# Ordering of the PEER top-k routing on VectorE with the score copies on ScalarE, for a two-layer hybrid kernel that interleaves dense passes with expert slots

A Trainium2 kernel in raw Bass, reviewed for correctness before it was run.

## The reference

~~~python
import jax, jax.numpy as jnp
from jax import lax
import numpy as np
D_MODEL = 1024
BATCH = 1
SEQ = 512
DEPTH = 2
ATT_WIDTH = D_MODEL // 2
ATT_HEADS = 8
HEAD_DIM = ATT_WIDTH // ATT_HEADS
Q_BLOCK = 128
GMLP_WIDTH = D_MODEL // 4
GMLP_GROUPS = 4
GMLP_GROUP_DIM = GMLP_WIDTH // GMLP_GROUPS
CHUNK = 128
CONV_WIDTH = D_MODEL // 4
CONV_GROUPS = 4
CONV_K = 3
MIX_WIDTH = ATT_WIDTH + GMLP_WIDTH + CONV_WIDTH
SPLIT_SIZES = (ATT_WIDTH, ATT_WIDTH, ATT_WIDTH, ATT_HEADS,
               GMLP_WIDTH, GMLP_WIDTH,
               CONV_WIDTH, CONV_WIDTH, CONV_WIDTH)
IN_COLS = sum(SPLIT_SIZES)
PEER_HEADS = 8
N_KEYS = 128
N_EXPERTS = N_KEYS * N_KEYS
PEER_TOPK = 16
D_KEY = 256
D_HALF = D_KEY // 2
PEER_CHUNK = 128
EPS = 1e-6
kernel_name = "hybrid_fox_gmlp_conv_peer"
def rmsnorm(x, g):
    x32 = x.astype(jnp.float32)
    y = x32 * lax.rsqrt(jnp.mean(x32 * x32, axis=-1, keepdims=True) + EPS)
    return (y * g.astype(jnp.float32)).astype(x.dtype)
def forgetting_attention(q, k, v, cum_logf):
    Bn, S, H, dh = q.shape
    nq = S // Q_BLOCK
    scale = dh ** -0.5
    kh = k.transpose(0, 2, 1, 3)
    vh = v.transpose(0, 2, 1, 3)
    Fk = cum_logf.transpose(0, 2, 1)
    qb = q.reshape(Bn, nq, Q_BLOCK, H, dh).transpose(1, 0, 3, 2, 4)
    Fq = Fk.reshape(Bn, H, nq, Q_BLOCK).transpose(2, 0, 1, 3)
    key_pos = jnp.arange(S)
    def block(args):
        q_blk, fq_blk, i = args
        q_pos = i * Q_BLOCK + jnp.arange(Q_BLOCK)
        logits = jnp.einsum('bhqd,bhkd->bhqk', q_blk, kh).astype(jnp.float32) * scale
        logits = logits + fq_blk[..., :, None] - Fk[..., None, :]
        mask = key_pos[None, :] <= q_pos[:, None]
        logits = jnp.where(mask, logits, -1e30)
        p = jax.nn.softmax(logits, axis=-1).astype(vh.dtype)
        return jnp.einsum('bhqk,bhkd->bhqd', p, vh)
    out = lax.map(block, (qb, Fq, jnp.arange(nq)))
    return out.transpose(1, 0, 3, 2, 4).reshape(Bn, S, H * dh)
def chunked_gmlp(zu, zv, sgu_g, w_spatial, b_spatial):
    Bn, S, _ = zu.shape
    u = jax.nn.gelu(zu)
    v = jax.nn.gelu(zv).reshape(Bn, S, GMLP_GROUPS, GMLP_GROUP_DIM)
    v = rmsnorm(v, sgu_g.reshape(GMLP_GROUPS, GMLP_GROUP_DIM))
    v = v.reshape(Bn, S // CHUNK, CHUNK, GMLP_GROUPS, GMLP_GROUP_DIM)
    tril = jnp.tril(jnp.ones((CHUNK, CHUNK), dtype=bool))
    w = jnp.where(tril[None], w_spatial, jnp.zeros_like(w_spatial))
    mixed = jnp.einsum('gts,bcsgd->bctgd', w, v) + b_spatial.T[:, :, None]
    return u * mixed.reshape(Bn, S, GMLP_WIDTH)
def causal_shift(x, n):
    return jnp.pad(x, ((0, 0), (n, 0), (0, 0)))[:, :x.shape[1], :]
def short_gated_conv(h_in, gate_b, gate_c, conv_w):
    z = gate_c * h_in
    y = conv_w[0] * causal_shift(z, 2) + conv_w[1] * causal_shift(z, 1) + conv_w[2] * z
    return gate_b * y
def peer_ffn(h, w_query, sub_keys, expert_u, expert_v):
    Bn, S, D = h.shape
    T = Bn * S
    ht = h.reshape(T, D)
    q = (ht @ w_query).reshape(T, PEER_HEADS, D_KEY)
    s1 = jnp.einsum('thd,kd->thk', q[..., :D_HALF], sub_keys[0]).astype(jnp.float32)
    s2 = jnp.einsum('thd,kd->thk', q[..., D_HALF:], sub_keys[1]).astype(jnp.float32)
    v1, i1 = lax.top_k(s1, PEER_TOPK)
    v2, i2 = lax.top_k(s2, PEER_TOPK)
    cand = (v1[..., :, None] + v2[..., None, :]).reshape(T, PEER_HEADS, PEER_TOPK * PEER_TOPK)
    sc, ci = lax.top_k(cand, PEER_TOPK)
    e_idx = (jnp.take_along_axis(i1, ci // PEER_TOPK, axis=-1) * N_KEYS
             + jnp.take_along_axis(i2, ci % PEER_TOPK, axis=-1))
    gate = jax.nn.softmax(sc, axis=-1).astype(h.dtype)
    nc = T // PEER_CHUNK
    def chunk(args):
        xc, ec, gc = args
        a = jnp.einsum('chkd,cd->chk', expert_u[ec], xc)
        w = jax.nn.gelu(a) * gc
        return jnp.einsum('chk,chkd->cd', w, expert_v[ec])
    out = lax.map(chunk, (ht.reshape(nc, PEER_CHUNK, D),
                          e_idx.reshape(nc, PEER_CHUNK, PEER_HEADS, PEER_TOPK),
                          gate.reshape(nc, PEER_CHUNK, PEER_HEADS, PEER_TOPK)))
    return out.reshape(Bn, S, D)
def setup_inputs(seed: int = 0) -> dict:
    key = jax.random.key(seed)
    ks = jax.random.split(key, 16)
    f32 = jnp.float32
    nrm = lambda k, shp: jax.random.normal(k, shp, dtype=f32)
    return {
        "x": nrm(ks[0], (BATCH, SEQ, D_MODEL)),
        "norm1_g": 1.0 + 0.05 * nrm(ks[1], (DEPTH, D_MODEL)),
        "w_in": nrm(ks[2], (DEPTH, D_MODEL, IN_COLS)) * D_MODEL ** -0.5,
        "b_forget": 3.0 + 0.5 * nrm(ks[3], (DEPTH, ATT_HEADS)),
        "sgu_norm_g": 1.0 + 0.05 * nrm(ks[4], (DEPTH, GMLP_WIDTH)),
        "w_spatial": nrm(ks[5], (DEPTH, GMLP_GROUPS, CHUNK, CHUNK)) * CHUNK ** -0.5,
        "b_spatial": 1.0 + 0.1 * nrm(ks[6], (DEPTH, GMLP_GROUPS, CHUNK)),
        "conv_w": nrm(ks[7], (DEPTH, CONV_K, CONV_WIDTH)) * CONV_K ** -0.5,
        "mix_norm_g": 1.0 + 0.05 * nrm(ks[8], (DEPTH, MIX_WIDTH)),
        "w_out": nrm(ks[9], (DEPTH, MIX_WIDTH, D_MODEL)) * MIX_WIDTH ** -0.5,
        "norm2_g": 1.0 + 0.05 * nrm(ks[10], (DEPTH, D_MODEL)),
        "w_query": nrm(ks[11], (DEPTH, D_MODEL, PEER_HEADS * D_KEY)) * D_MODEL ** -0.5,
        "sub_keys": nrm(ks[12], (DEPTH, 2, N_KEYS, D_HALF)) * D_HALF ** -0.5,
        "expert_u": nrm(ks[13], (DEPTH, N_EXPERTS, D_MODEL)) * D_MODEL ** -0.5,
        "expert_v": nrm(ks[14], (DEPTH, N_EXPERTS, D_MODEL)) * PEER_HEADS ** -0.5,
        "final_g": 1.0 + 0.05 * nrm(ks[15], (D_MODEL,)),
    }
def reference(x, norm1_g, w_in, b_forget, sgu_norm_g, w_spatial, b_spatial, conv_w,
              mix_norm_g, w_out, norm2_g, w_query, sub_keys, expert_u, expert_v, final_g):
    Bn, S, _ = x.shape
    split_at = [int(s) for s in np.cumsum(SPLIT_SIZES)[:-1]]
    for l in range(DEPTH):
        h = rmsnorm(x, norm1_g[l])
        z = h @ w_in[l]
        zq, zk, zv, zf, gu, gv, c_in, c_b, c_c = jnp.split(z, split_at, axis=-1)
        logf = jax.nn.log_sigmoid((zf + b_forget[l]).astype(jnp.float32))
        cum_logf = jnp.cumsum(logf, axis=1)
        shp = (Bn, S, ATT_HEADS, HEAD_DIM)
        o_att = forgetting_attention(zq.reshape(shp), zk.reshape(shp), zv.reshape(shp), cum_logf)
        o_gmlp = chunked_gmlp(gu, gv, sgu_norm_g[l], w_spatial[l], b_spatial[l])
        o_conv = short_gated_conv(c_in, c_b, c_c, conv_w[l])
        g = mix_norm_g[l]
        mixed = jnp.concatenate([
            rmsnorm(o_att, g[:ATT_WIDTH]),
            rmsnorm(o_gmlp, g[ATT_WIDTH:ATT_WIDTH + GMLP_WIDTH]),
            rmsnorm(o_conv, g[ATT_WIDTH + GMLP_WIDTH:]),
        ], axis=-1)
        x = x + mixed @ w_out[l]
        h2 = rmsnorm(x, norm2_g[l])
        x = x + peer_ffn(h2, w_query[l], sub_keys[l], expert_u[l], expert_v[l])
    return rmsnorm(x, final_g)
_drawn_inputs = setup_inputs
def setup_inputs(seed=0):
    import zlib
    import numpy as np
    out = dict(_drawn_inputs(seed))
    spreads = {}
    factors = {}
    for name, (base, spread) in spreads.items():
        noise = np.random.default_rng([zlib.crc32(name.encode()), seed]).standard_normal(out[name].shape)
        drawn = base * np.exp(spread * noise) if base else spread * noise
        out[name] = __import__('jax').numpy.asarray(drawn.astype(out[name].dtype))
    for name, factor in factors.items():
        out[name] = (out[name] * factor).astype(out[name].dtype)
    return out
~~~

## The kernel before

This version read memory that it had not written, or went out of bounds:

~~~text
RuntimeError: Attempt to read data for sbuf tensor scores (id: 18) accessed memory that's uninitialized
~~~

Parts that the change does not touch are left out, as marked.

~~~python
from contextlib import ExitStack
import concourse.bass as bass
from concourse import mybir
ALU = mybir.AluOpType
ACT = mybir.ActivationFunctionType
AX = mybir.AxisListType
F32 = mybir.dt.float32
BF16 = mybir.dt.bfloat16
U32 = mybir.dt.uint32
P = 128
HALF = P // 2
EPS = 1e-6
NEG = -3.0e38
MASKED = -1e30
COLS = 256
NBUF = 8
UNITBUF = 4
RING = 4
GROUP = 1
BODY = 8
ACT_LAG, DVE_LAG, POOL_LAG = 5, 5, 10
ADD_AT = 4
NORM_STEPS = 12
P_STEP, PV_STEP, OUT_STEP, AT_STEP, ATT_TAIL = 2, 4, 5, 6, 7
def trunk_kernel(nc, x_d, norm1_g, w_in, b_forget, sgu_g, w_spatial, b_spatial, conv_w, mix_g, w_out,
                 norm2_g, w_query, sub_keys, uv, final_g, out_d):
    L = norm1_g.shape[0]
    T, D = x_d.shape
    TILES = T // P
    DC = D // P
    H = b_forget.shape[1]
    AW = D // 2
    DH = AW // H
    GW = sgu_g.shape[1]
    GG = w_spatial.shape[2]
    GD = GW // GG
    CW = conv_w.shape[3] * P
    CC = CW // P
    AC = AW // P
    GC = GW // P
    KEYS = sub_keys.shape[3]
    NE = uv.shape[0] // L
    PH = w_query.shape[3] // 2 // P
    UNITS = 2 * PH
    K = 16
    SLOTS = PH * K
    HC = 2
    CHUNKS = PH // HC
    CS = HC * K
    SCALE = float(DH) ** -0.5
    O_Q, O_K, O_V = 0, AW, 2 * AW
    O_F = 3 * AW
    O_G = O_F + H
    O_C = O_G + 2 * GW
    runs = [[0], [1], list(range(2, TILES))], [list(range(a, a + 2)) for a in range(0, TILES, 2)]
    passes = [(l, tiles) for l in range(L) for tiles in runs[min(l, 1)]]
    NP = len(passes)
    MT = max(len(tiles) for _, tiles in passes)
    first_seq = [sum(len(tiles) for _, tiles in passes[:p]) for p in range(NP + 1)]
    tile_of = [t for _, tiles in passes for t in tiles]
    def opens_layer(p):
        return p == 0 or passes[p - 1][0] != passes[p][0]
    def closes_layer(p):
        return p == NP - 1 or passes[p + 1][0] != passes[p][0]
    IN = (("G", 0), ("G", 1), ("CC", 0), ("CI", 0), ("CB", 0), ("V", 0), ("V", 1),
          ("Q", 0), ("Q", 1), ("K", 0), ("K", 1))
    N_OUT = D // COLS
    NQ = UNITS * P // COLS
    units = list(IN) + [("O", f) for f in range(N_OUT)] + [("QY", c) for c in range(NQ)]
    NU = len(units)
    OUT_PARTS = {"OC": (2, AC + GC, DC), "OG": (1, AC, AC + GC), "OA": (0, 0, AC)}
    def turns(p):
        nt = len(passes[p][1])
        order = [("T1", i, f) for i in range(nt) for f in range(2)] + [("ZF",)] + list(IN) + [("GM",), ("CS",), ("GT",)]
        for s in range(nt * H + ATT_TAIL):
            order += [("S", s)] if s < nt * H else []
            order += [("P", s - P_STEP)] if P_STEP <= s < nt * H + P_STEP else []
            order += [("AT", s // H - 1)] if s >= H and s % H == AT_STEP else []
        order += [(n, f) for f in range(N_OUT) for n in OUT_PARTS]
        order += [("T2", i, f) for i in range(nt) for f in range(2)]
        order += [("QY", 0)]
        for c in range(1, NQ):
            order += [("QY", c), ("SC", c - 1)]
        return order + [("SC", NQ - 1)]
    place, at = {}, 0
    for p in range(NP):
        for key in turns(p):
            place[p, key] = at
            at += 1
    def turn(p, *key):
        return place[p, key]
    def unit_steps(nt):
        return 5 if nt > 1 else 3
    def out_steps(nt, name):
        return nt + 1 if name == "OA" else 1
    QUERY_AT = 2
    def tail_steps(nt):
        return 3
    def steps_to_queries(p):
        nt = len(passes[p][1])
        return (2 * NORM_STEPS + 4 * nt + nt + len(IN) * unit_steps(nt) + 4 + 3 * (nt * H + ATT_TAIL)
                + N_OUT * sum(out_steps(nt, name) for name in OUT_PARTS))
    def pass_steps(p):
        nt = len(passes[p][1])
        return steps_to_queries(p) + NQ * unit_steps(nt) + tail_steps(nt)
    OPEN = steps_to_queries(0) + QUERY_AT * unit_steps(len(passes[0][1])) + 3
    def slots_of(p):
        return len(passes[p][1]) * SLOTS
    def first_slot(p):
        return first_seq[p] * SLOTS
    NSLOTS = first_slot(NP)
    def pace(p):
        if p == 0:
            return 0, 20
        if p == 1:
            return 20, 20 + (first_slot(2) - 40) * 3 // 5 if len(passes[1][1]) == 1 else first_slot(1) - 20
        if p == 2 and len(passes[1][1]) == 1:
            return pace(1)[1], first_slot(2) - 20
        return first_slot(p - 1), first_slot(p) - 20
    step_table = []
    def steps_done(n):
        total = 0
        for p in range(NP):
            a, b = pace(p)
            lo = OPEN if p == 0 else 0
            total += lo + (pass_steps(p) - lo) * min(max(n + 1 - a, 0), b - a) // (b - a)
        return total + max(n + 1 - first_slot(NP - 1), 0)
    def due(n):
        return steps_done(n) if n >= 0 else OPEN
    def route_at(r):
        seq = r // CHUNKS
        if seq in first_seq and r % CHUNKS == 0:
            return CS * r - 18, 2
        return CS * (r - 1), 1
    def routes(n):
        return [r for r in range(1, NSLOTS // CS) if 0 <= n - route_at(r)[0] < -(-26 // route_at(r)[1])]
    def exp_slot(r):
        a, n = route_at(r)
        return a + 15 // n + 1
    def chunk_no(seq, c):
        return CHUNKS * seq + c
    ctx = ExitStack()
    with ctx:
        def sb(name, shape, dt=F32):
            return ctx.enter_context(nc.sbuf_tensor(name, shape, dt))
        def sem(name):
            return ctx.enter_context(nc.semaphore(name))
        banks = [ctx.enter_context(nc.psum_tensor(f"bank{n}", [P, 512], F32)) for n in range(RING)]
        heads = [ctx.enter_context(nc.psum_tensor(f"heads{n}", [P, 512], F32)) for n in range(2)]
        acc = [ctx.enter_context(nc.psum_tensor(f"acc{n}", [P, 512], F32)) for n in range(2)]
        x = sb("x", [P, TILES, D])
        arena = sb("arena", [P, NBUF, 2 * D])
        diag = sb("diag", [P, NBUF, HALF])
        wring = [sb(f"unit{n}", [P, DC, COLS]) for n in range(UNITBUF)]
        wf = sb("wf", [P, DC, H])
        hT = sb("hT", [P, DC, MT * P])
        mixC = sb("mixC", [P, CC, MT * P])
        h_nat = sb("h_nat", [P, 3, D])
        gain = sb("gain", [P, D])
        scores = sb("scores", [P, 2, UNITS, KEYS])
        kT = sb("kT", [P, AC, T])
        v_nat = sb("v_nat", [P, TILES, AW])
        qT = sb("qT", [P, AC, MT * P])
        ug = sb("ug", [P, MT, 2 * GW])
        Frow = sb("Frow", [H, T])
        region = sb("region", [P, 2576])
        junk16 = sb("junk16", [P, 512], BF16)
        onehot = sb("onehot", [P, CS * K])
        small = sb("small", [P, 320])
        ident = sb("ident", [P, P])
        identc = sb("identc", [P, HALF])
        ident16 = sb("ident16", [P, P], BF16)
        causal = sb("causal", [P, P], BF16)
        drs = sb("drs", [P, MT, P])
        keysT = sb("keysT", [P, 2, KEYS])
        wsp = sb("wsp", [P, GG, P])
        sgu_b = sb("sgu_b", [P, GW])
        g1 = sb("g1", [P, L, DC])
        bsp = sb("bsp", [P, L, GG])
        mixg = sb("mixg", [P, L, DC])
        cw = sb("cw", [P, L, 3, CC])
        bf = sb("bf", [H, L])
        ones = sb("ones", [P, 2])
        carry = sb("carry", [P, CC, 2])
        iota = sb("iota", [P, K])
        gate = sb("gate", [P, 2, SLOTS])
        eidx = sb("eidx", [P, 2, SLOTS], U32)
        dots = sb("dots", [P, BODY])
        gelu = sb("gelu", [P, BODY])
        wts = sb("wts", [P, BODY])
        stat = sb("stat", [P, 112])
        neghalf = sb("neghalf", [P, 16])
        def cut(region, at, shape):
            n = 1
            for s in shape:
                n *= s
# ... lines 197 to 320 left out
        def _(sp):
            def load_unit(p, name, f):
                l, n = passes[p][0], unit_no(p, name, f)
                if n >= UNITBUF:
                    m = turn(*last_reader((n - UNITBUF) // NU, (n - UNITBUF) % NU))
# ... lines 326 to 334 left out
            def load_forget(p):
                if p:
                    m = turn(p - 1, "ZF")
                    sp.wait_ge(full[m % RING], m // RING + 1)
                sp.dma_start(wf[:], w_in[passes[p][0], :, :, O_F:O_F + H]).then_inc(s_wf, 16)
            def load_layer(p):
                l = passes[p][0]
                if p:
                    for key in (("GM",), ("SC", NQ - 1)):
                        m = turn(p - 1, *key)
                        sp.wait_ge(full[m % RING], m // RING + 1)
# ... lines 346 to 351 left out
            def load_x(t):
                sp.dma_start(x[:, t, :], x_d[t * P:(t + 1) * P, :]).then_inc(s_xin[t], 16)
            for t in passes[0][1]:
                load_x(t)
            sp.dma_start(g1[:], norm1_g.rearrange("l (c p) -> p l c", p=P), allow_slow_non_contiguous=True).then_inc(s_const, 16)
# ... lines 357 to 360 left out
            for p in range(NP):
                load_forget(p)
                for k, (name, f) in enumerate(units):
                    load_unit(p, name, f)
                    if k == UNITBUF - 1:
                        if opens_layer(p):
                            load_layer(p)
                        if p == 0:
                            for t in range(TILES):
                                if t not in passes[0][1]:
                                    load_x(t)
            sp.wait_ge(s_h, first_seq[NP])
# ... lines 373 to 379 left out
        def _(pool):
# ... lines 381 to 403 left out
            def dense(p):
                l, tiles = passes[p]
                nt = len(tiles)
                if opens_layer(p):
                    pool.wait_ge(s_layer, 16 * 3 * (l + 1))
# ... lines 409 to 431 left out
            def last_norms(p):
                for t in range(TILES):
                    if t not in passes[p][1]:
                        yield from final(t)
            work, count = all_steps(dense, last_norms), [0]
# ... lines 437 to 448 left out
            advance(work, 10 ** 6, count)
            for t in passes[NP - 1][1]:
                advance(final(t), 10 ** 6, count)
        @block.scalar
        def _(act):
# ... lines 454 to 477 left out
            def dense(p):
                l, tiles = passes[p]
                nt, t0, q0 = len(tiles), tiles[0], first_seq[p]
                N = nt * P
                for i, t in enumerate(tiles):
                    if l == 0:
                        act.wait_ge(s_xin[t], 16)
# ... lines 485 to 503 left out
                            two = slice(2 * f, 2 * f + 2)
                            if name == "G":
                                copy_out(ug[:, 0:nt, cols], p, "G", f, func=ACT.Gelu_apprx_tanh)
                            elif name == "CC":
                                copy_out(c_c[:, :, 0:N], p, "CC", f)
                            elif name == "V":
                                copy_out(v_nat[:, t0:t0 + nt, cols], p, "V", f)
                            elif name == "Q":
                                copy_out(qT[:, two, 0:N], p, "Q", f, scale=SCALE)
                            elif name == "K":
                                copy_out(kT[:, two, t0 * P:t0 * P + N], p, "K", f)
                        yield 1
                yield 1
                act.wait_ge(s_og, p + 1)
                for i in range(nt):
                    square(ug[:, i, 0:GW], junk16, ssm[:, 2 + i:3 + i])
                yield from idle(3)
                for s in range(nt * H + ATT_TAIL):
                    if s < nt * H:
                        i, h = s // H, s % H
                        W = (tiles[i] + 1) * P
                        b = banks[turn(p, "S", s) % RING]
                        if s >= 2:
                            wait_full(act, p, "P", s - 2)
                        act.wait_ge(s_nmax, q0 * H + s + 1)
                        ins = nc.scalar.activation(prob[:, s % 2, 0:W], b[:, 0:W], ACT.Exp, bias=nmax[:, s % 2:s % 2 + 1],
                                                   accum_out=rsum[:, i * H + h:i * H + h + 1])
                        is_free(ins, p, "S", s)
                    if s >= H and s % H == OUT_STEP:
                        i = s // H - 1
                        act.wait_ge(s_oh, q0 + i + 1)
                        square(o_att[:, i, :], junk16, ssm[:, i:i + 1])
                    yield 1
                    if P_STEP <= s < nt * H + P_STEP:
                        v = s - P_STEP
                        if v >= 2:
                            act.wait_ge(s_pv, q0 * H + v - 1)
                        copy_out(probT[:, v % 2, 0:(tiles[v // H] + 1) * P], p, "P", v)
                    yield from (1, 1)
                yield from idle(N_OUT * sum(out_steps(nt, name) for name in OUT_PARTS))
                for i, t in enumerate(tiles):
                    act.wait_ge(s_x, q0 + i + 1)
                    square(x[:, t, :], junk, ss2[:, i:i + 1])
                yield from idle(NORM_STEPS)
                for i in range(nt):
                    for f in range(2):
                        copy_out(hT[:, f * 4:(f + 1) * 4, i * P:(i + 1) * P], p, "T2", i, f)
                        yield 1
                def take_scores(c):
                    b = wait_full(act, p, "SC", c)
                    for i in range(nt):
                        seq = q0 + i
                        if c == 0 and seq >= 2:
                            act.wait_ge(s_idx, chunk_no(seq - 2, CHUNKS - 1) + 1)
                        ins = nc.scalar.activation(scores[:, seq % 2, 2 * c:2 * c + 2, :],
                                                   b[:, i * 2 * KEYS:(i + 1) * 2 * KEYS].rearrange(
                                                       "p (a b) -> p a b", a=2), ACT.Copy)
                    is_free(ins, p, "SC", c)
                for c in range(NQ):
                    for e in range(unit_steps(nt)):
                        if e == 1 and c:
                            take_scores(c - 1)
                        if e == unit_steps(nt) - 1:
                            copy_out(qy[:, c % 2, 0:2 * N], p, "QY", c)
                        if p == 0 and (c, e) == (QUERY_AT, 2):
                            gate_exp(0, 0)
                        yield 1
                for e in range(tail_steps(nt)):
                    if e == 1:
                        take_scores(NQ - 1)
                    yield 1
            def final(t):
                act.wait_ge(s_xe, (L - 1) * TILES + t + 1)
                square(x[:, t, :], junk, ssf[:, t:t + 1])
                yield from idle(5)
            def last_norms(p):
                for t in range(TILES):
                    if t not in passes[p][1]:
                        yield from final(t)
            act.wait_ge(s_const, 16 * 5)
            act.wait_ge(s_setup, 10)
            work, count = all_steps(dense, last_norms), [0]
            advance(work, OPEN, count)
            for n in range(0, NSLOTS, GROUP):
                seq, j, b = n // SLOTS, n % SLOTS, n % BODY
                for g in range(GROUP):
                    advance(work, due(n + g - ACT_LAG) - count[0], count)
                    for r in routes(n + g):
                        if exp_slot(r) == n + g:
                            gate_exp(r // CHUNKS, r % CHUNKS)
                if j % CS == 0:
                    act.wait_ge(s_gates, chunk_no(seq, j // CS) + 1)
                group = slice(b, b + GROUP)
                act.wait_ge(s_dot, n + GROUP)
                nc.scalar.activation(gelu[:, group], dots[:, group], ACT.Gelu_apprx_tanh).then_inc(s_ge, GROUP)
                act.wait_ge(s_ge, n + GROUP)
                for g in range(GROUP):
                    nc.scalar.activation(wts[:, b + g:b + g + 1], gelu[:, b + g:b + g + 1], ACT.Copy,
                                         scale=gate[:, seq % 2, j + g:j + g + 1]).then_inc(s_wt, 1)
                act.wait_ge(s_wt, n + GROUP)
                if n + GROUP > NBUF:
                    act.wait_ge(s_used, n + GROUP - NBUF)
                for g in range(GROUP):
                    nc.scalar.activation(diag[:, (n + g) % NBUF, :], identc[:], ACT.Copy,
                                         scale=wts[:, b + g:b + g + 1]).then_inc(s_dg, 1)
            advance(work, 10 ** 6, count)
            for t in passes[NP - 1][1]:
                advance(final(t), 10 ** 6, count)
        @block.vector
        def _(dve):
            V = nc.vector
            steps = [0]
            def step(ins):
                steps[0] += 1
                ins.then_inc(s_vec, 1)
                dve.wait_ge(s_vec, steps[0])
            roots = [0]
            def mean_square(dst, src, width):
                return V.tensor_scalar(dst, src, 1.0 / width, EPS, ALU.mult, ALU.add)
            def ask_roots(ins):
                ins.then_inc(s_ms, 1)
                roots[0] += 1
            def routing(l, seq, c):
                for k in range(HC):
                    yield from topk_head(seq, c * HC + k, k)
                step(V.tensor_copy(dn, top[:, :, 0]))
                V.tensor_tensor(top, top, dn.unsqueeze(2).broadcast_to([P, HC, K]), ALU.subtract).then_inc(s_gexp, 1)
                yield 1
                yield from expert_numbers(l, seq, c)
                dve.wait_ge(s_sc, chunk_no(seq, c) + 1)
                step(V.tensor_reduce(dn, top, AX.X, ALU.add))
                step(V.reciprocal(dn, dn))
                V.tensor_tensor(gate[:, seq % 2, c * CS:(c + 1) * CS].rearrange("p (h k) -> p h k", h=HC), top,
                                dn.unsqueeze(2).broadcast_to([P, HC, K]), ALU.mult).then_inc(s_gates, 1)
            def topk_head(seq, h, k):
                for half in range(2):
                    s, v, n = scores[:, seq % 2, 2 * h + half, :], vals[:, 2 * k + half, :], kidx[:, 2 * k + half, :]
                    step(V.max(v[:, 0:8], s))
                    V.max_index(n[:, 0:8], v[:, 0:8], s)
                    yield 1
                    step(V.match_replace(s, v[:, 0:8], s, NEG))
                    step(V.max(v[:, 8:16], s))
                    step(V.max_index(n[:, 8:16], v[:, 8:16], s))
                    yield 1
                s, v, n = cand, top[:, k, :], tidx[:, k, :]
                step(V.tensor_tensor(s.rearrange("p (a b) -> p a b", a=K),
                                     vals[:, 2 * k, :].unsqueeze(2).broadcast_to([P, K, K]),
                                     vals[:, 2 * k + 1, :].unsqueeze(1).broadcast_to([P, K, K]), ALU.add))
                yield 1
                step(V.max(v[:, 0:8], s))
                V.max_index(n[:, 0:8], v[:, 0:8], s)
                yield 1
                step(V.match_replace(s, v[:, 0:8], s, NEG))
                step(V.max(v[:, 8:16], s))
                yield 1
                step(V.max_index(n[:, 8:16], v[:, 8:16], s))
            def expert_numbers(l, seq, c):
                places = tidx.rearrange("p h k -> p (h k)")
                oh = onehot[:].rearrange("p (a b) -> p a b", b=K)
                oh4 = onehot[:].rearrange("p (h a b) -> p h a b", h=HC, b=K)
                for half in range(2):
                    if half == 0:
                        step(V.tensor_scalar(tsel, places, 4, None, ALU.logical_shift_right))
                    else:
                        step(V.tensor_scalar(tsel, places, 15, None, ALU.bitwise_and))
                    V.tensor_copy(tself, tsel)
                    yield 1
                    ep = epart[:, half, :]
                    ep3 = ep.rearrange("p (h k) -> p h k", h=HC)
                    step(V.tensor_copy(ep3, kidx.rearrange("p (h f) k -> p h f k", f=2)[:, :, half, :]))
                    yield 1
                    step(V.tensor_tensor(oh, iota[:].unsqueeze(1).broadcast_to([P, CS, K]),
                                         tself.unsqueeze(2).broadcast_to([P, CS, K]), ALU.is_equal))
                    yield 1
                    step(V.tensor_tensor(oh4, oh4, ep3.unsqueeze(2).broadcast_to([P, HC, K, K]), ALU.mult))
                    yield 1
                    step(V.tensor_reduce(ep, oh, AX.X, ALU.add))
                    yield 1
                step(V.scalar_tensor_tensor(out=epart[:, 0, :], in0=epart[:, 0, :], scalar=float(KEYS),
                                            in1=epart[:, 1, :], op0=ALU.mult, op1=ALU.add))
                step(V.tensor_scalar(epart[:, 0, :], epart[:, 0, :], float(l * NE), None, ALU.add))
                V.tensor_copy(eidx[:, seq % 2, c * CS:(c + 1) * CS], epart[:, 0, :]).then_inc(s_idx, 1)
                dve.wait_ge(s_idx, chunk_no(seq, c) + 1)
            def dense(p):
                l, tiles = passes[p]
                nt, t0, q0 = len(tiles), tiles[0], first_seq[p]
                N = nt * P
                done = squares_before[p]
                yield from idle(3)
                dve.wait_ge(s_sq, done + nt)
                ask_roots(mean_square(r1[:, 0:nt], ss[:, 0:nt], D))
                yield from idle(NORM_STEPS - 3)
                for i in range(nt):
                    for f in range(2):
                        b = wait_full(dve, p, "T1", i, f)
                        is_free(V.tensor_tensor(hT[:, f * 4:(f + 1) * 4, i * P:(i + 1) * P],
                                                b[:].rearrange("p (c n) -> p c n", c=4),
                                                g1[:, l, f * 4:(f + 1) * 4].unsqueeze(2).broadcast_to([P, 4, P]),
                                                ALU.mult), p, "T1", i, f)
                        yield 1
                yield from idle(nt - 1)
                b = wait_full(dve, p, "ZF")
                is_free(V.tensor_scalar(zf[0:H, 0, 0:N], b[0:H, 0:N], bf[:, l:l + 1], None, ALU.add), p, "ZF")
                wait_freed(dve, p, "ZF")
                V.scalar_tensor_tensor(out=zf[0:H, 1, 0:N], in0=zf[0:H, 0, 0:N], scalar=-1.0, in1=zf[0:H, 0, 0:N],
                                       op0=ALU.mult, op1=ALU.min).then_inc(s_zf, 1)
                yield 1
                F = Frow[:, t0 * P:t0 * P + N]
                last = unit_steps(nt) - 1
                for name, f in IN:
                    for e in range(unit_steps(nt)):
                        if (name, f, e) == ("G", 0, 1):
                            dve.wait_ge(s_sp, p + 1)
                            step(V.scalar_tensor_tensor(out=zf[0:H, 0, 0:N], in0=zf[0:H, 0, 0:N], scalar=0.0,
                                                        in1=zf[0:H, 1, 0:N], op0=ALU.min, op1=ALU.subtract))
                            step(V.tensor_scalar(zf[0:H, 0, 0:N], zf[0:H, 0, 0:N], -1.0, None, ALU.mult))
                        if (name, f, e) == ("G", 0, 2):
                            if t0:
                                step(V.tensor_tensor(zf[0:H, 0, 0:1], zf[0:H, 0, 0:1], Frow[:, t0 * P - 1:t0 * P], ALU.add))
                            step(V.memset(zf[0:H, 1, 0:N], 1.0))
                            V.tensor_tensor_scan(F, zf[0:H, 1, 0:N], zf[0:H, 0, 0:N], 0.0, ALU.mult, ALU.add)\
                             .then_inc(s_F, 1)
                        gv = ug[:, 0:nt, GW:2 * GW]
                        if (name, e) == ("CC", 0):
                            wait_freed(dve, p, "G", 1)
                            step(V.tensor_tensor(vn[:, 0:nt, :], gv, gv, ALU.mult))
                        if (name, e) == ("CC", 1):
                            step(V.tensor_reduce(gs[:, 0:nt * GG], vn[:, 0:nt, :].rearrange("p i (g d) -> p (i g) d", g=GG),
                                                 AX.X, ALU.add))
                            ask_roots(mean_square(gr[:, 0:nt * GG], gs[:, 0:nt * GG], GD))
                        if (name, e) == ("CI", 0):
                            dve.wait_ge(s_rms, roots[0])
                            dve.wait_ge(s_layer, 16 * 3 * (l + 1))
                            step(V.tensor_tensor(vn[:, 0:nt, :].rearrange("p i (g d) -> p i g d", g=GG),
                                                 gv.rearrange("p i (g d) -> p i g d", g=GG),
                                                 gr[:, 0:nt * GG].rearrange("p (i g) -> p i g", i=nt).unsqueeze(3)
                                                 .broadcast_to([P, nt, GG, GD]), ALU.mult))
                            V.tensor_tensor(vn[:, 0:nt, :], vn[:, 0:nt, :],
                                            sgu_b[:].unsqueeze(1).broadcast_to([P, nt, GW]), ALU.mult).then_inc(s_vn, 1)
                        if (name, e) == ("CI", 1):
                            if t0:
                                step(V.tensor_copy(zpad[:, :, 0:2], carry[:]))
                            else:
                                step(V.memset(zpad[:, :, 0:2], 0.0))
                        if (name, e) == ("CI", last):
                            wait_freed(dve, p, "CC", 0)
                            b = wait_full(dve, p, "CI", 0)
                            is_free(V.tensor_tensor(zpad[:, :, 2:N + 2], b[:, 0:2 * N].rearrange("p (c n) -> p c n", c=CC),
                                                    c_c[:, :, 0:N], ALU.mult), p, "CI", 0)
                        if name == "CB" and e < CC:
                            y = y_cv[:, e, 0:N]
                            wait_freed(dve, p, "CI", 0)
                            step(V.tensor_scalar(y, zpad[:, e, 0:N], cw[:, l, 0, e:e + 1], None, ALU.mult))
                            step(V.scalar_tensor_tensor(out=y, in0=zpad[:, e, 1:N + 1], scalar=cw[:, l, 1, e:e + 1], in1=y,
                                                        op0=ALU.mult, op1=ALU.add))
                            step(V.scalar_tensor_tensor(out=y, in0=zpad[:, e, 2:N + 2], scalar=cw[:, l, 2, e:e + 1], in1=y,
                                                        op0=ALU.mult, op1=ALU.add))
                            if e == 1 and not closes_layer(p):
                                step(V.tensor_copy(carry[:], zpad[:, :, N:N + 2]))
                        if (name, e) == ("CB", last):
                            y = y_cv[:, :, 0:N]
                            b = wait_full(dve, p, "CB", 0)
                            is_free(V.tensor_tensor(y, b[:, 0:2 * N].rearrange("p (c n) -> p c n", c=CC), y, ALU.mult),
                                    p, "CB", 0)
                            wait_freed(dve, p, "CB", 0)
                            V.tensor_tensor(mixC[:, :, 0:N], y, mixg[:, l, AC + GC:DC].unsqueeze(2).broadcast_to([P, CC, N]),
                                            ALU.mult).then_inc(s_cv, 1)
                        yield 1
                b = wait_full(dve, p, "GM")
                for g in range(GG):
                    sl = slice(g * GD, (g + 1) * GD)
# ... lines 775 to 788 left out
                for s in range(nt * H + ATT_TAIL):
                    if s < nt * H:
                        W, d = (tiles[s // H] + 1) * P, s % 2
                        b = wait_full(dve, p, "S", s)
                        if s >= 2:
# ... lines 794 to 822 left out
                for f in range(N_OUT):
                    cols = slice(f * COLS, (f + 1) * COLS)
                    for name, (k, _, _) in OUT_PARTS.items():
                        yield from idle(out_steps(nt, name) - 1)
                        b = wait_full(dve, p, name, f)
                        if name != "OC":
                            wait_freed(dve, p, "OC" if name == "OG" else "OG", f)
                        for i, t in enumerate(tiles):
                            xs = x[:, t, cols]
                            ins = V.scalar_tensor_tensor(out=xs, in0=b[:, i * COLS:(i + 1) * COLS],
# ... lines 833 to 844 left out
                dve.wait_ge(s_gain, 16 * (l + 1))
                for i, t in enumerate(tiles):
                    V.scalar_tensor_tensor(out=h_nat[:, (q0 + i) % 3, :], in0=x[:, t, :], scalar=r2[:, i:i + 1],
                                           in1=gain[:], op0=ALU.mult, op1=ALU.mult).then_inc(s_h, 1)
# ... lines 849 to 878 left out
            def last_norms(p):
                for t in range(TILES):
                    if t not in passes[p][1]:
                        yield from final(t)
            work, count = all_steps(dense, last_norms), [0]
            advance(work, OPEN, count)
            plan = {}
            for n in range(NSLOTS):
                seq, j = n // SLOTS, n % SLOTS
                for r in routes(n):
                    if n == route_at(r)[0]:
                        plan[r] = routing(passes[0][0] + r // CHUNKS // TILES, r // CHUNKS, r % CHUNKS)
                    for _ in range(route_at(r)[1]):
                        next(plan[r], None)
# ... lines 893 to 902 left out
            advance(work, 10 ** 6, count)
            for t in passes[NP - 1][1]:
                advance(final(t), 10 ** 6, count)
        @block.tensor
        def _(pe):
            def mm(out, lhsT, rhs, start, stop):
                return nc.tensor.matmul(out, lhsT, rhs, start=start, stop=stop)
            def dense(p):
                l, tiles = passes[p]
                nt, t0, q0 = len(tiles), tiles[0], first_seq[p]
                N = nt * P
                UN = nt * H
                yield from idle(NORM_STEPS)
                for i, t in enumerate(tiles):
                    pe.wait_ge(s_drs, q0 + i + 1)
                    for f in range(2):
# ... lines 919 to 983 left out
                for s in range(UN + ATT_TAIL):
                    if s < UN:
                        i, h = s // H, s % H
                        W = (tiles[i] + 1) * P
# ... lines 988 to 993 left out
                    if P_STEP <= s < UN + P_STEP:
                        v = s - P_STEP
                        wait_freed(pe, p, "S", v)
                        b = wait_free(pe, p, "P", v)
                        for c in range(tiles[v // H] + 1):
                            ins = nc.tensor.transpose(b[:, c * P:(c + 1) * P], prob[:, v % 2, c * P:(c + 1) * P], ident[:])
                        is_full(ins, p, "P", v)
                    yield 1
                    if PV_STEP <= s < UN + PV_STEP:
# ... lines 1003 to 1005 left out
                        if h == 0 and q0 + i >= 2:
                            pe.wait_ge(s_oh, q0 + i - 1)
                        nk = tiles[i] + 1
                        for c in range(nk):
                            ins = mm(heads[(q0 + i) % 2][:, h * DH:(h + 1) * DH], probT[:, w % 2, c * P:(c + 1) * P],
# ... lines 1011 to 1053 left out
                def unit_scores(c):
                    wait_freed(pe, p, "QY", c)
                    b = wait_free(pe, p, "SC", c)
                    for i in range(nt):
                        for u in range(2):
                            ins = mm(b[:, (2 * i + u) * KEYS:(2 * i + u + 1) * KEYS],
                                     qy[:, c % 2, u * N + i * P:u * N + (i + 1) * P], keysT[:, u, :], True, True)
                    is_full(ins, p, "SC", c)
                if opens_layer(p):
                    pe.wait_ge(s_layer, 16 * 3 * (l + 1))
# ... lines 1064 to 1093 left out
def kernel(x, norm1_g, w_in, b_forget, sgu_norm_g, w_spatial, b_spatial, conv_w, mix_norm_g, w_out,
# ... lines 1095 to 1101 left out
    L, D = norm1_g.shape
# ... lines 1103 to 1121 left out
    for name, a in arrays.items():
        a = np.ascontiguousarray(a)
        fed[f"in_{name}"] = a
        args.append(nc.dram_tensor(f"in_{name}", a.shape, mybir.dt.from_np(a.dtype), kind="ExternalInput").ap())
    out = nc.dram_tensor("out_0", arrays["x"].shape, F32, kind="ExternalOutput").ap()
# ... lines 1127 to 1130 left out
~~~

## The change

The kernel interleaves the dense work of each pass with a per-slot stream of expert gathers, dot products and accumulations, and it routes later chunks of heads while earlier chunks are being consumed. The change gives VectorE an explicit dependency on ScalarE before it searches a head's scores. A new table `pass_of` maps a tile's sequence number to its pass, and `topk_head` waits until the PSUM bank of that head's `"SC"` turn has been released. That release marks the point where ScalarE has copied the scores to SBUF.

~~~diff
--- before.py
+++ after.py
@@ -57,8 +57,9 @@
     NP = len(passes)
     MT = max(len(tiles) for _, tiles in passes)
     first_seq = [sum(len(tiles) for _, tiles in passes[:p]) for p in range(NP + 1)]
     tile_of = [t for _, tiles in passes for t in tiles]
+    pass_of = [p for p, (_, tiles) in enumerate(passes) for t in tiles]
     def opens_layer(p):
         return p == 0 or passes[p - 1][0] != passes[p][0]
     def closes_layer(p):
         return p == NP - 1 or passes[p + 1][0] != passes[p][0]
@@ -635,8 +636,9 @@
                 step(V.reciprocal(dn, dn))
                 V.tensor_tensor(gate[:, seq % 2, c * CS:(c + 1) * CS].rearrange("p (h k) -> p h k", h=HC), top,
                                 dn.unsqueeze(2).broadcast_to([P, HC, K]), ALU.mult).then_inc(s_gates, 1)
             def topk_head(seq, h, k):
+                wait_freed(dve, pass_of[seq], "SC", h)
                 for half in range(2):
                     s, v, n = scores[:, seq % 2, 2 * h + half, :], vals[:, 2 * k + half, :], kidx[:, 2 * k + half, :]
                     step(V.max(v[:, 0:8], s))
                     V.max_index(n[:, 0:8], v[:, 0:8], s)
~~~

## The check

The check is the build for the chip, then a run in the instruction-level simulator with its race detector on. The run must end, and the outputs must be finite and agree with the reference within bounds. The ways it can end:

A. it passes
B. a data race: two accesses to the same memory (SBUF, PSUM or DRAM) that nothing orders, a PSUM bank conflict among them
C. a semaphore race: a wait that different increments can meet, or an increment or clear that is not ordered with a wait and can change what the wait sees
D. deadlock or hang: instructions wait on each other for ever, whether the build finds the cycle, the simulator stops, or the run times out
E. NaN or inf turns up in an output or on the way
F. wrong values: finite, but they differ from the reference by more than the check allows
G. a read of memory that was never written or still holds another tile's data, or an access out of bounds
H. the build refuses the kernel: no space, an operand or instruction that the hardware rules do not allow, or a check of the builder such as low-precision accumulation
I. the chip stops the program with an error

## The review, before the run

**The new wait as a dependency.** `pass_of` is [0,1,2,2,3,3,4,4], which agrees with `first_seq` = [0,1,2,4,6,8]. `NQ` is 16·128/256 = 8, and unit c holds both halves of head c. So `("SC", h)` for h in 0..7 names the right turn. `take_scores` calls `is_free(ins, p, "SC", c)` on its last activation, so the release follows the writes to `scores`. The key, the index and the producer are right, and the unwritten read of `scores` is closed.

**Semaphore value.** Pass 0 has 17 turns up to `GT`, 17 in attention, 12 for the output and 2 for `T2`. `QY 0` is therefore turn 48, `SC 0` is 50, `SC 1` is 52 and `SC 2` is 54. If `wait_freed` counts as the visible `full` waits do, `SC 2` needs count 14 on ring entry 2. `SC 0` at turn 50 gives count 13. Only ScalarE's copy of `SC 2` can supply the fourteenth.

**Where VectorE waits.** `route_at(1)` is (0, 1), so at n = 0 the slot loop creates `plan[1]` and runs `next(plan[r], None)`. That enters `topk_head(0, 2, 0)`, whose first statement now waits for `SC 2` of pass 0. It stands in the loop body before the elided lines that should hold the slot's dense advance and dot product.

**Where ScalarE releases it.**
- For nt = 1, `steps_to_queries(0)` is 24+4+1+33+4+45+16 = 127, so `OPEN` is 127+6+3 = 136.
- The opening therefore ends at the yield of (c, e) = (2, 2), the step of `gate_exp(0, 0)`. Only `take_scores(0)` and `take_scores(1)` have run.
- `take_scores(2)` is at (3, 1), two steps later. Pass 0 spreads its remaining 18 steps over slots 0 to 20, and ScalarE advances to `due(n - 5)`.
- Two extra steps need 18·(n−4)//20 ≥ 2, which first holds at n = 7.

**The cycle.** Before slot 7, ScalarE must pass `act.wait_ge(s_dot, n + GROUP)` for n = 0 to 6. Already at n = 0 it waits for one dot. The elided VectorE lines very probably produce that dot, after the routing step of the same slot. VectorE waits at slot 0 for a copy that ScalarE reaches at slot 7, and ScalarE waits at slot 0 for VectorE's first dot. The Trainium skill's architecture overview describes engines as separate instruction streams joined only by semaphores, so neither queue can step past its wait. Moving the dot ahead of the routing within a slot would not help, since slots 1 to 6 remain.

**A second place of the same kind.** `route_at(4)` is (110, 2) and needs `SC 0` of pass 1. `pace(1)` is (20, 149) for 154 steps. That score copy is step 132, which ScalarE reaches at about n = 135. VectorE would block at slot 110 even if slot 0 were repaired.

**Closed or minor.**
- Heads 0 and 1 of the opening chunk are copied within `OPEN`, so those waits can be met.
- Reuse of `scores` is guarded by `act.wait_ge(s_idx, chunk_no(seq - 2, CHUNKS - 1) + 1)`.
- A late wait on the ring semaphore is harmless, because it is a greater-or-equal test on a rising count and PE waits for each release before it refills the bank, so the releases come one after another.
- No operand, shape, dtype or allocation changes, so a refusal over space or operands is unlikely.
- Numerics are untouched and are never reached.

**Least trust:** `wait_freed(dve, pass_of[seq], "SC", h)` executed from `plan[1]` at slot 0, against the `OPEN` / `pace` / `ACT_LAG` schedule. The remaining doubt is the elided body of VectorE's slot loop, in case dots are produced elsewhere.

Chances: A 2%, B 1%, C 1%, D 92%, E 0.5%, F 0.5%, G 2%, H 0.5%, I 0.5%.

Forecast: D

## The result

The version deadlocked.

~~~text
DeadlockException: Deadlock detected!
simulate(): machine quiescent with 40 timeline(s) still parked — deadlock:
  core 0 I-107: parked on SemWait { wait: SyncWait { sync_type: semaphore, id: 115, ant_name: Some("bank1_full"), wait_mode: sem_ge_imm, wait_value: Some(14), wait_reg: None }, receive_overhead_ns: 0 }
  core 0 I-13864: parked on SemWait { wait: SyncWait { sync_type: semaphore, id: 120, ant_name: Some("bank2_free"), wait_mode: sem_ge_imm, wait_value: Some(14), wait_reg: None }, receive_overhead_ns: 7 }
  core 0 I-13866: parked on DeviceAcquire { device: Engine { engine: DVE, component: WAIT_STAGE }, role: OTHER, parts: DeviceParts { mask: 65535, mode: 0 } }
  core 0 I-13868: parked on DeviceAcquire { device: Engine { engine: DVE, component: WAIT_STAGE }, role: OTHER, parts: DeviceParts { mask: 65535, mode: 0 } }
  core 0 I-13869: parked on DeviceAcquire { device: Engine { engine: DVE, component: WAIT_STAGE }, role: OTHER, parts: DeviceParts { mask: 65535, mode: 0 } }
  core 0 I-13871: parked on DeviceAcquire { device: Engine { engine: DVE, component: WAIT_STAGE }, role: OTHER, parts: DeviceParts { mask: 65535, mode: 0 } }
  core 0 I-13873: parked on DeviceAcquire { device: Engine { engine: DVE, component: WAIT_STAGE }, role: OTHER, parts: DeviceParts { mask: 65535, mode: 0 } }
  core 0 I-13875: parked on DeviceAcquire { device: Engine { engine: DVE, component: WAIT_STAGE }, role: OTHER, parts: DeviceParts { mask: 65535, mode: 0 } }
  core 0 I-20134: parked on DeviceAcquire { device: Engine { engine: PE, component: WAIT_STAGE }, role: OTHER, parts: DeviceParts { mask: 65535, mode: 0 } }
  core 0 I-20134: parked on SemWait { wait: SyncWait { sync_type: semaphore, id: 155, ant_name: Some("diag_ready"), wait_mode: sem_ge_imm, wait_value: Some(1), wait_reg: None }, receive_overhead_ns: 29 }
  core 0 I-20135: parked on DeviceAcquire { device: Engine { engine: PE, component: WAIT_STAGE }, role: OTHER, parts: DeviceParts { mask: 65535, mode: 0 } }
  core 0 I-20136: parked on DeviceAcquire { device: Engine { engine: PE, component: WAIT_STAGE }, role: OTHER, parts: DeviceParts { mask: 65535, mode: 0 } }
  core 0 I-20137: parked on DeviceAcquire { device: Engine { engine: PE, component: WAIT_STAGE }, role: OTHER, parts: DeviceParts { mask: 65535, mode: 0 } }
  core 0 I-20139: parked on DeviceAcquire { device: Engine { engine: PE, component: WAIT_STAGE }, role: OTHER, parts: DeviceParts { mask: 65535, mode: 0 } }
  core 0 I-28476: parked on DeviceAcquire { device: Engine { engine: DVE, component: WAIT_STAGE }, role: OTHER, parts: DeviceParts { mask: 65535, mode: 0 } }
[cut]
~~~

## The repair

A later version passed the same check. Against the failing version:

~~~diff
--- before.py
+++ after.py
@@ -108,37 +108,39 @@
     def slots_of(p):
         return len(passes[p][1]) * SLOTS
     def first_slot(p):
         return first_seq[p] * SLOTS
     NSLOTS = first_slot(NP)
     def pace(p):
         if p == 0:
             return 0, 20
         if p == 1:
-            return 20, 20 + (first_slot(2) - 40) * 3 // 5 if len(passes[1][1]) == 1 else first_slot(1) - 20
+            return 20, first_slot(1) - 23
         if p == 2 and len(passes[1][1]) == 1:
             return pace(1)[1], first_slot(2) - 20
         return first_slot(p - 1), first_slot(p) - 20
     step_table = []
     def steps_done(n):
         total = 0
         for p in range(NP):
             a, b = pace(p)
             lo = OPEN if p == 0 else 0
             total += lo + (pass_steps(p) - lo) * min(max(n + 1 - a, 0), b - a) // (b - a)
         return total + max(n + 1 - first_slot(NP - 1), 0)
     def due(n):
         return steps_done(n) if n >= 0 else OPEN
     def route_at(r):
         seq = r // CHUNKS
         if seq in first_seq and r % CHUNKS == 0:
             return CS * r - 18, 2
-        return CS * (r - 1), 1
+        p = pass_of[seq]
+        c = r - first_seq[p] * CHUNKS
+        return (12, 2) if r == 1 else (first_slot(p) + 27 * (c - 1) + (5 if len(passes[p][1]) == 1 else 0), 1)
     def routes(n):
         return [r for r in range(1, NSLOTS // CS) if 0 <= n - route_at(r)[0] < -(-26 // route_at(r)[1])]
     def exp_slot(r):
         a, n = route_at(r)
         return a + 15 // n + 1
     def chunk_no(seq, c):
         return CHUNKS * seq + c
     ctx = ExitStack()
     with ctx:
~~~

## Which parts matter

Each of these was run through the same check:

- only the part of the repair at lines 117 to 117 (from `return 20, 20 + (first_slot(2) - 40) * 3 // 5 if len(passes[1][1]) == `) of the failing version: deadlocked, as before
- only the part of the repair at lines 135 to 135 (from `return CS * (r - 1), 1`) of the failing version: deadlocked, as before

## Why

**Waiter.** On VectorE, the slot loop reaches n = 0 after `advance(work, OPEN, count)`. The old `route_at(1)` is `CS * (1 - 1)` = 0, so slot 0 creates `plan[1]` and runs `next(plan[r], None)`. Chunk 1 begins with head 2. The first statement of `topk_head` is now `wait_freed(dve, pass_of[seq], "SC", h)`, for `("SC", 2)` of pass 0.

That turn is number 54: 17 up to `GT`, 17 in attention, 12 for output, 2 for `T2`, then `QY 0` at 48, `SC 0` at 50, `SC 1` at 52, `QY 3` at 53 and `SC 2` at 54. It uses ring entry 54 % 4 = 2 with count 54 // 4 + 1 = 14. The tool shows exactly this: `bank2_free` with `wait_value: Some(14)`, and the next instructions parked on the DVE wait stage.

**Holder.** The release comes from ScalarE's `take_scores(2)`, step 138 of pass 0. `OPEN` is 136. ScalarE then advances to `due(n + g - ACT_LAG)`, which gives 136 + 18·(n−4)//20 and first reaches 138 at n = 7. In ScalarE's stream the copy therefore stands after `act.wait_ge(s_dot, n + GROUP)` for n = 0 to 6.

**Cycle.** VectorE, at slot 0, waits for a copy that ScalarE's code places at slot 7. ScalarE cannot finish slot 0 until `s_dot` reaches 1, which is presumably VectorE's work for that slot.

The tool also shows PE parked on `diag_ready` at 1, so no diagonal had been made. A waiter on `bank1_full` at 14, the count of `QY 3` (turn 53), shows that PE had not filled that bank. The matmul of `SC 2` comes among those of `QY 3`, after the 136 steps of `OPEN`, and PE was still at the first `diag_ready` count, so the input of the awaited copy was missing too.

**Repair.** It keeps the wait and changes the schedule, so it cures the ordering and does not silence the check. Two places are needed, and the part runs confirm it, since either one alone still deadlocked.

- `(12, 2) if r == 1` starts chunk 1 at slot 12. ScalarE copies `SC 2` at slot 7 and `SC 3` at slot 10, and VectorE asks for them at slots 12 and 15.
- `return 20, first_slot(1) - 23` ends pass 1's pace at slot 105 in place of 149. Chunk 4 still starts at slot 110 and needs `SC 0` of pass 1, which is step 132 of 154. Under the old pace ScalarE reaches it at n = 135, beyond the slot where VectorE stops. Under the new pace it is n = 97, and the last copy, `SC 7`, falls at n = 109.

The spacing of 27 and the offset of 5 for the other chunks belong to the same part as `(12, 2)`, so no run separates them. By the arithmetic chunk 2 stays at slot 32, and the other moves are not needed to meet the `"SC"` waits. They do bear on a wait in the other direction. In pass 3 ScalarE reaches `act.wait_ge(s_idx, chunk_no(seq - 2, CHUNKS - 1) + 1)` for seq 5, which needs chunk 15, at slot 459. The old start of chunk 15, slot 448, puts its `s_idx` increment in the 26th step, at VectorE's slot 473, which is 14 slots ahead while `arena` and `dots` hold eight. The new start, 418, puts it at slot 443. A repair with only `(12, 2)` and the pace change was not run, and by this count it would probably stop there.

**Not settled.** The tool's list is cut, so ScalarE's own parked instruction is not printed. It could be `s_dot` or, less likely, `s_gates`; VectorE increments `s_gates` in the shown code, and presumably `s_dot` in its slot loop. The slot loops of VectorE and PE are partly left out. The messages of the two part runs are not printed, so slot 110 as the stop of the route-only run is counted, not shown. That the `bank1_full` waiter is the sync engine's weight load is an inference from its low number.

## On a chip

A chip would hang as well, since each engine has its own instruction stream and VectorE's wait could never be met. The Trainium skill's page on debugging hangs lists an unsatisfiable set of semaphore waits as a cause of kernel hangs, with an execute timeout as the result; no chip run is shown.

## The review in hindsight

The deciding step was to find both ends of the new wait in the slot schedule. "VectorE waits at slot 0 for a copy that ScalarE reaches at slot 7, and ScalarE waits at slot 0 for VectorE's first dot." The predicted count, 14 on ring entry 2, is the one the tool printed.

The second place also held: "VectorE would block at slot 110 even if slot 0 were repaired." The run with only the `route_at` change still deadlocked, which agrees with it, though that run's message is not printed.

One gap is small. The review followed ScalarE as the only engine behind the release. The tool shows PE held at `diag_ready` at 1, and the matmul feeding `SC 2` comes after the steps of `OPEN`, so it had not run either. PE's slot loop is left out, so its position could not be counted. The doubt about where the dot is produced was marked as a doubt, and the forecast did not rest on its place within the slot. A second gap is that the review named the `s_idx` wait as the guard on reuse of `scores`, which it is, but did not count whether VectorE can meet it at ScalarE's slot 459.

## What to carry to other kernels

When a missing dependency is repaired with a wait, find the increment in the producer's own instruction stream and list every wait that stands before it. If one of those needs work that the waiting engine issues later, the wait turns a premature read into a deadlock, and the schedule has to move. In a slot-paced kernel, count the slot of the consumer and of the producer, lag included, for each chunk of each pass and not only for the first that blocks, and do the same for the waits that run the other way, such as those on buffer reuse.
